# A change to a kernel

A Trainium2 kernel in raw Bass. Each change is traced through the code before it is run; then its result is given, and at the end why.

## The inputs

From the reference program:

~~~python
D_MODEL = 1024
BATCH = 1
SEQ = 256
DEPTH = 1
A_HEADS = 8
A_HEAD_DIM = 64
A_WIDTH = A_HEADS * A_HEAD_DIM
DILATED_PATTERNS = ((128, 1), (512, 4), (2048, 16))
BAND_BLOCK = 128
B_HEADS = 4
QK_NOPE_DIM = 128
QK_ROPE_DIM = 64
QK_HEAD_DIM = QK_NOPE_DIM + QK_ROPE_DIM
V_HEAD_DIM = 128
Q_LORA_RANK = 256
KV_LORA_RANK = 256
B_WIDTH = B_HEADS * V_HEAD_DIM
ROPE_THETA = 10000.0
Q_BLOCK = 128
MIX_WIDTH = A_WIDTH + B_WIDTH
IN_PROJ_WIDTH = 3 * A_WIDTH + Q_LORA_RANK + KV_LORA_RANK + QK_ROPE_DIM
NUM_BUCKETS = 32
MAX_DISTANCE = 2048
N_EXPERTS = 32
TOP_K = 4
D_FF = D_MODEL
SWIGLU_LIMIT = 7.0
SWIGLU_ALPHA = 1.702
EXPERT_BLOCK = 256
RMS_EPS = 1e-6
kernel_name = 'hybrid_dilated_mla_moe_block'
_drawn_inputs = setup_inputs
def setup_inputs(seed: int = 0) -> dict:
    key = jax.random.key(seed)
    ks = jax.random.split(key, 20)
    f32 = jnp.float32
    def nrm(k, shape, scale):
        return jax.random.normal(k, shape, f32) * scale
    def gain(k, shape):
        return 1.0 + 0.02 * jax.random.normal(k, shape, f32)
    L = DEPTH
    return {
        'x': nrm(ks[0], (BATCH, SEQ, D_MODEL), 1.0),
        'attn_norm_g': gain(ks[1], (L, D_MODEL)),
        'w_in': nrm(ks[2], (L, D_MODEL, IN_PROJ_WIDTH), D_MODEL ** -0.5),
        'a_q_norm_g': gain(ks[3], (L, A_HEAD_DIM)),
        'a_k_norm_g': gain(ks[4], (L, A_HEAD_DIM)),
        'rel_bias': nrm(ks[5], (NUM_BUCKETS, A_HEADS), 0.5),
        'q_a_norm_g': gain(ks[6], (L, Q_LORA_RANK)),
        'w_q_b': nrm(ks[7], (L, Q_LORA_RANK, B_HEADS * QK_HEAD_DIM), Q_LORA_RANK ** -0.5),
        'kv_a_norm_g': gain(ks[8], (L, KV_LORA_RANK)),
        'w_kv_b': nrm(ks[9], (L, KV_LORA_RANK, B_HEADS * (QK_NOPE_DIM + V_HEAD_DIM)), KV_LORA_RANK ** -0.5),
        'b_q_norm_g': gain(ks[10], (L, QK_HEAD_DIM)),
        'b_k_norm_g': gain(ks[11], (L, QK_HEAD_DIM)),
        'w_out': nrm(ks[12], (L, MIX_WIDTH, D_MODEL), MIX_WIDTH ** -0.5),
        'ffn_norm_g': gain(ks[13], (L, D_MODEL)),
        'router_w': nrm(ks[14], (L, D_MODEL, N_EXPERTS), D_MODEL ** -0.5),
        'router_b': nrm(ks[15], (L, N_EXPERTS), 0.01),
        'w_gate_up': nrm(ks[16], (L, N_EXPERTS, D_MODEL, 2 * D_FF), D_MODEL ** -0.5),
        'b_gate_up': nrm(ks[17], (L, N_EXPERTS, 2 * D_FF), 0.02),
        'w_down': nrm(ks[18], (L, N_EXPERTS, D_FF, D_MODEL), D_FF ** -0.5),
        'b_down': nrm(ks[19], (L, N_EXPERTS, D_MODEL), 0.02),
    }
def setup_inputs(seed=0):
    import zlib
    import numpy as np
    out = dict(_drawn_inputs(seed))
    spreads = {}
    factors = {'attn_norm_g': 3.108,
     'a_q_norm_g': 2.935,
     'a_k_norm_g': 6.662,
     'q_a_norm_g': 4.427,
     'b_q_norm_g': 3.984,
     'b_k_norm_g': 4.424,
     'b_gate_up': 5.194,
     'b_down': 21.341,
     'kv_a_norm_g': 3.209,
     'ffn_norm_g': 2.863,
     'router_b': 10.185}
    for name, (base, spread) in spreads.items():
        noise = np.random.default_rng([zlib.crc32(name.encode()), seed]).standard_normal(out[name].shape)
        drawn = base * np.exp(spread * noise) if base else spread * noise
        out[name] = jnp.asarray(drawn.astype(out[name].dtype))
    for name, factor in factors.items():
        out[name] = (out[name] * factor).astype(out[name].dtype)
    return out
~~~

## The kernel

This version passes the check below. Parts that the changes do not touch are left out, as marked.

~~~python
from contextlib import ExitStack
import numpy as np
# ... lines 3 to 8 stand in the diff
AX = mybir.AxisListType.X
P = 128
SEQ, D = 256, 1024
TT = SEQ // P
KD = D // P
HALF = 512
A_HEADS, A_DIM, A_WIDTH = 8, 64, 512
B_HEADS, NOPE, ROPE, V_DIM = 4, 128, 64, 128
QK_DIM = NOPE + ROPE
LORA = 256
# ... lines 19 to 21 left out
EXPERTS, TOP_K, FF = 32, 4, 1024
LIMIT, ALPHA = 7.0, 1.702
EPS = 1e-6
BUCKETS, MAX_DIST = 32, 2048
NEG = -1e30
LOW = -3e38
SLOT = 64
MAX_MORE = 16
# ... lines 30 to 36 stand in the diff
    before = np.triu(np.ones((P, P), np.float32), 1)
    ones = np.ones((P, P), np.float32)
    q, k = np.arange(P)[:, None], np.arange(P)[None, :]
    causal = np.concatenate([np.zeros((P, P)), np.where(k <= q, 0.0, NEG)], 1).astype(np.float32)
    inv = (np.float32(10000.0) ** (-np.arange(0, ROPE, 2, dtype=np.float32) / np.float32(ROPE))).astype(np.float32)
    ang = np.arange(SEQ, dtype=np.float32)[:, None] * inv[None, :]
    cos, sin = np.cos(ang).astype(np.float32), np.sin(ang).astype(np.float32)
    cc = np.concatenate([cos, cos], 1).reshape(TT, P, ROPE).transpose(1, 0, 2).reshape(P, TT * ROPE)
# ... lines 45 to 51 stand in the diff
    log_b = half + (np.log(df / half) / np.float32(np.log(MAX_DIST / half)) * half).astype(np.int32)
    bucket = np.where(d < half, np.maximum(d, 0), np.minimum(log_b, BUCKETS - 1))
    count = sum(((d >= 0) & (d <= w) & (d % r == 0)).astype(np.float32) for w, r in ((128, 1), (512, 4), (2048, 16)))
    onehot = (bucket[None, :] == np.arange(BUCKETS)[:, None]).astype(np.float32)
# ... lines 56 to 62 stand in the diff
        assert len(set(self.names)) == len(self.names)
    def at(self, name):
        return self.names.index(name) + 1
    def done(self, name, instruction):
        assert self.names[self.next] == name, (self.names[self.next], name)
        self.next += 1
        instruction.then_inc(self.sem, 1)
def layer_kernel(nc, x, attn_norm_g, w_in, a_q_norm_g, a_k_norm_g, rel_bias, q_a_norm_g, w_q_b, kv_a_norm_g,
                 w_kv_b, b_q_norm_g, b_k_norm_g, w_out, ffn_norm_g, router_w, router_b, w_gate_up, b_gate_up,
                 w_down, b_down, c_all, c_rel, out):
    with ExitStack() as ctx:
        def sb(name, shape, dt=F32):
            return ctx.enter_context(nc.sbuf_tensor(name, shape, dt))
        def sem(name):
            return ctx.enter_context(nc.semaphore(name))
        ring = sb("ring", [P, 2 * KD * 2 * FF])
        dring = sb("dring", [P, KD * D])
        GU = [ring[:, b * KD * 2 * FF:(b + 1) * KD * 2 * FF].rearrange("p (k n) -> p k n", k=KD) for b in range(2)]
# ... lines 81 to 90 stand in the diff
        gq_rope = sb("gq_rope", [P, ROPE])
        gk_rope = sb("gk_rope", [P, ROPE])
# ... lines 93 to 98 stand in the diff
        rs1 = short[:, 768:1024].rearrange("p (h r) -> p h r", h=B_HEADS)
# ... lines 100 to 102 left out
        slot_e = sb("slot_e", [1, SLOTS], I32)
        turns = sb("turns", [1, 2], I32)
        dram_bias = nc.dram_tensor("dram_bias", (A_HEADS, P, 384), F32)
        def cut(t, at, n):
            return t[:, at:at + n]
        c0 = 0
        ident = cut(ca, c0, P); c0 += P
        iota = cut(ca, c0, 64); c0 += 64
        before = cut(ca, c0, P); c0 += P
        ones = cut(ca, c0, P); c0 += P
        causal = cut(ca, c0, 2 * P); c0 += 2 * P
        cos2 = cut(ca, c0, TT * ROPE).rearrange("p (t r) -> p t r", t=TT); c0 += TT * ROPE
# ... lines 115 to 120 stand in the diff
        def chunks_of(g, chunks=NCHUNK, groups=GROUPS):
# ... lines 122 to 139 left out
        bias_a = tcut(A_HEADS * SEQ).rearrange("p (h t) -> p h t", h=A_HEADS)
# ... lines 141 to 160 left out
        s0 = 0
# ... lines 162 to 165 left out
        r_x, r_2 = scut(TT), scut(TT)
# ... lines 167 to 174 left out
        g_den = scut(TT)
# ... lines 176 to 182 stand in the diff
            r0 += n
            return rt[:, r0 - n:r0]
        pos = rcut(TT * EXPERTS).rearrange("p (t e) -> p t e", t=TT)
        gate = rcut(TT * EXPERTS).rearrange("p (t e) -> p t e", t=TT)
        slot_first = rcut(SLOTS)
        rel_pos = [rcut(TT) for _ in range(2)]
        slot_gate = [rcut(TT) for _ in range(2)]
        R = sqw
# ... lines 191 to 196 left out
        table_in = R[0:EXPERTS, 320:320 + 3 * MORE]
        tdist = R[0:EXPERTS, 400:400 + MORE]
# ... lines 199 to 212 stand in the diff
        y_banks = bank[4:8]
        y_acc = [y_banks[0:2], y_banks[2:4]]
        jobs = [("gA", "dve", "gA")]
# ... lines 216 to 237 left out
        jobs += [(f"hT{t}{g}", "dve", f"hT{t}{g}") for t, g in ((0, 0), (1, 0), (0, 1))]
# ... lines 239 to 249 stand in the diff
                     + ["pK0", "pK1"]
# ... lines 251 to 253 left out
                     + [f"{n}{t}" for t in range(2) for n in ("tnk", "trq", "trk", "tak")]
# ... lines 255 to 260 stand in the diff
                    + [f"{n}{t}" for t in range(2) for n in ("sumq", "rq", "sumk", "addk", "rk", "sumA", "rAq", "rAk", "nscale", "kpe", "kscale")]
                    + [f"{n}{t}" for t in range(2) for n in ("tnq", "taq")]
# ... lines 263 to 268 stand in the diff
                    + ["posr0", "pos0", "posr1", "pos1", "sel00", "sel01", "cnt", "x1", "x2", "x3"]
# ... lines 270 to 273 left out
        POOL = Steps(pool_steps,
# ... lines 275 to 306 stand in the diff
        @block.sync
        def _(sp):
            w_rows = w_in[0].rearrange("(k p) n -> p k n", p=P)
            w_out_rows = w_out[0].rearrange("(k p) n -> p k n", p=P)
            sp.dma_start(xs[:, 0, :], x[0, 0:P, :]).then_inc(ld["x0"], 16)
            sp.dma_start(ca[:, 0:P], c_all[:, 0:P]).then_inc(ld["ident"], 16)
            sp.dma_start(xs[:, 1, :], x[0, P:SEQ, :]).then_inc(ld["x1"], 16)
            for k in range(0, KD, KD // 2):
                sp.dma_start(w_c[:, k:k + KD // 2], w_rows[:, k:k + KD // 2, C_COL:C_COL + 512]).then_inc(ld[f"wC{2 * k // KD}"], 16)
            sp.dma_start(w_kpe, w_rows[:, :, KPE_COL:KPE_COL + ROPE]).then_inc(ld["wE"], 16)
            for k in range(0, KD, KD // 2):
                sp.dma_start(w_k[:, k:k + KD // 2], w_rows[:, k:k + KD // 2, 512:1024]).then_inc(ld[f"wK{2 * k // KD}"], 16)
            sp.dma_start(ca[:, P:], c_all[:, P:]).then_inc(ld["const"], 16)
# ... lines 320 to 323 left out
            sp.wait_ge(dve_steps, DVE.at("rel"))
            sp.dma_start(dram_bias[:, :, :], rel_rev.unsqueeze(1).to_broadcast([A_HEADS, P, 384])).then_inc(st_bias, 16)
            sp.dma_start(w_out_sb[0], w_out_rows[:, :, 0:HALF]).then_inc(ld["wout0"], 16)
            sp.wait_ge(st_bias, 16)
            sp.dma_start(bias_a, bass.AP(dram_bias, P - 1, [[384 - 1, P], [P * 384, A_HEADS], [1, SEQ]])).then_inc(ld["bias_a"], 16)
            sp.dma_start(w_out_sb[1], w_out_rows[:, :, HALF:D]).then_inc(ld["wout1"], 16)
# ... lines 330 to 384 left out
        def _(pe):
            def begin(name):
                n = job_at[name]
                if n >= 8:
                    _, engine, step = jobs[n - 8]
                    if engine == "dve":
                        pe.wait_ge(dve_steps, DVE.at(step))
                    else:
                        pe.wait_ge(act_steps, ACTS.at(step))
                return bank[n % 8]
# ... lines 395 to 521 left out
            def logits(t):
                b = begin(f"lg{t}")
                for k in range(KD):
                    if k % 4 == 0:
                        pe.wait_ge(dve_steps, DVE.at(f"hT{t}{k // 4}"))
# ... lines 527 to 538 left out
            pe.wait_ge(dve_steps, DVE.at("mask0"))
# ... lines 540 to 542 left out
            pe.wait_ge(dve_steps, DVE.at("mask1"))
            PE.done("rank1", nc.tensor.matmul(b[:, 0:EXPERTS], before, mask[:, 1, :], start=False, stop=True))
# ... lines 545 to 555 stand in the diff
                    for h in range(2):
                        last = nc.tensor.matmul(y_acc[t][h][:, :], GT[:, t * P:(t + 1) * P], y_sb[:, h, :],
# ... lines 558 to 629 stand in the diff
            def own(name):
                act.wait_ge(act_steps, ACTS.at(name))
            act.dma_start(gr_a[:, :], attn_norm_g[0].rearrange("(k p) -> k p", p=P)).then_inc(ld["g_attn"], 16)
            for at, g, n in ((0, ffn_norm_g, 8), (8, q_a_norm_g, 2), (10, kv_a_norm_g, 2)):
                act.dma_start(gr[at:at + n, :], g[0].rearrange("(k p) -> k p", p=P)).then_inc(ld["gains"], 16)
            for at, g in ((12, a_q_norm_g), (13, a_k_norm_g)):
                act.dma_start(gr[at:at + 1, :].rearrange("p (h n) -> p h n", h=2),
                              g[0:1, :].unsqueeze(1).to_broadcast([1, 2, A_DIM])).then_inc(ld["gains"], 16)
            for at, g in ((14, b_q_norm_g), (15, b_k_norm_g)):
                act.dma_start(gr[at:at + 1, :], g[0:1, 0:NOPE]).then_inc(ld["gains"], 16)
            act.dma_start(gq_rope[:, :], b_q_norm_g[0:1, NOPE:QK_DIM].to_broadcast([P, ROPE])).then_inc(ld["gains"], 16)
            act.dma_start(gk_rope[:, :], b_k_norm_g[0:1, NOPE:QK_DIM].to_broadcast([P, ROPE])).then_inc(ld["gains"], 16)
            act.dma_start(rel_tab, c_rel[:, :]).then_inc(ld["rel"], 16)
            act.dma_start(rel_sb, rel_bias[:, :]).then_inc(ld["rel"], 16)
            act.dma_start(router_bias[:, :], router_b[0:1, :].to_broadcast([P, EXPERTS])).then_inc(ld["small"], 16)
# ... lines 645 to 649 left out
            def scaled(name, o, n, r):
                act.wait_ge(pe_steps, PE.at(name))
                ACTS.done(name, nc.scalar.activation(o, bank[job_at[name] % 8][:, 0:n], ACT.Copy, scale=r))
            for t in range(TT):
# ... lines 654 to 657 left out
                for g, n in ((0, "sqc"), (1, "sqc_b")):
                    ACTS.done(f"{n}{t}", nc.scalar.activation(sq[:, 0:LORA], pr[:, t, C_COL + g * LORA:C_COL + (g + 1) * LORA], ACT.Square,
                                                              scale=float(LORA) ** -0.5, accum_out=r_c[:, t, g:g + 1]))
# ... lines 661 to 665 left out
            for t in range(TT):
# ... lines 667 to 681 left out
                if t:
                    act.wait_ge(dve_steps, DVE.at(f"sumA{t - 1}"))
                ACTS.done(f"sqa{t}", nc.scalar.activation(sq[:, 0:1024], pr[:, t, 0:1024], ACT.Square))
            scaled("pV0", pr[:, 0, 1024:1536], 512, r_x[:, 0:1])
            def copied(name, o, i):
                act.wait_ge(pe_steps, PE.at(name))
# ... lines 688 to 690 left out
            act.wait_ge(ld["bias_a"], 16)
# ... lines 692 to 697 left out
            for t in range(TT):
                act.wait_ge(dve_steps, DVE.at(f"max{t}"))
# ... lines 700 to 703 left out
            for g in range(0, 6, 2):
                copied(f"P1{g}", probT1[g], bank[job_at[f"P1{g}"] % 8][:, :])
# ... lines 706 to 714 stand in the diff
                ACTS.done(f"sq2_{t}{g}", nc.scalar.activation(hn[:, t, half], xs[:, t, half], ACT.Square, scale=float(D) ** -0.5,
                                                              accum_out=ss_2[:, t, g:g + 1]))
# ... lines 717 to 723 stand in the diff
            square(1, 1)
            normalise(1)
            for t in range(TT):
# ... lines 727 to 745 stand in the diff
                    last.then_inc(y_ready, 1)
        @block.vector
        def _(dve):
            V = nc.vector
            def own(name):
                dve.wait_ge(dve_steps, DVE.at(name))
            def ps(name, rows=P):
                dve.wait_ge(pe_steps, PE.at(name))
                return bank[job_at[name] % 8][0:rows, :]
# ... lines 755 to 765 left out
            for t in range(TT):
                dve.wait_ge(act_steps, ACTS.at(f"sqx{t}"))
# ... lines 768 to 843 left out
            def mean2(t):
                dve.wait_ge(act_steps, ACTS.at(f"sq2_{t}1"))
# ... lines 846 to 848 left out
            def logits(t):
                src = ps(f"lg{t}")
                dve.wait_ge(pool_steps, POOL.at(f"p2{t}"))
                DVE.done(f"lg{t}", V.scalar_tensor_tensor(lg[:, t, 0:EXPERTS], src[:, 0:EXPERTS], r_2[:, t:t + 1], router_bias[:, :],
                                                          ALU.mult, ALU.add))
            def choose(t):
# ... lines 855 to 859 left out
                own(f"top{t}")
# ... lines 861 to 870 stand in the diff
            mean2(0)
# ... lines 872 to 884 left out
            for t in range(TT):
                src = ps(f"rank{t}")
                DVE.done(f"posr{t}", V.scalar_tensor_tensor(pos[:, t, :], src[:, 0:EXPERTS], 1.0, mask[:, t, :], ALU.add, ALU.mult))
                own(f"posr{t}")
# ... lines 889 to 895 stand in the diff
            DVE.done("x1", V.tensor_scalar(extra[0:E], cnt[0:E], float(SLOT), None, ALU.is_gt))
# ... lines 897 to 900 left out
            for t in range(TT):
                dve.wait_ge(act_steps, ACTS.at(f"exp{t}"))
# ... lines 903 to 905 left out
                own(f"gden{t}")
# ... lines 907 to 913 stand in the diff
            DVE.done("tge", V.tensor_scalar(tlow, tdist, 0.0, None, ALU.is_ge))
# ... lines 915 to 917 left out
            own("tA")
# ... lines 919 to 925 stand in the diff
                    if engine == "act":
                        dve.wait_ge(act_steps, ACTS.at(step))
# ... lines 928 to 934 stand in the diff
            DVE.done("turns_less", V.tensor_scalar(turns[0:1, 1:2], pairs[0:1], float(EXPERTS // 2 - 1), None, ALU.add))
            DVE.done("turns", V.tensor_scalar(turns[0:1, 0:1], pairs[0:1], float(EXPERTS // 2), None, ALU.add))
            DVE.done("slots_e", V.tensor_copy(slot_e[0:1, EXPERTS:SLOTS], table[0:1, 2 * MORE:3 * MORE]))
            DVE.done("main_e", V.tensor_copy(slot_e[0:1, 0:EXPERTS], expert_id[0:1, :]))
# ... lines 939 to 960 stand in the diff
                    dve.wait_ge(gate_ready, n + 1)
                    dve.wait_ge(up_ready, n + 1)
# ... lines 963 to 971 stand in the diff
                    V.tensor_tensor(y_out[:, t, h * HALF:(h + 1) * HALF], y_acc[t][h][:, :], xs[:, t, h * HALF:(h + 1) * HALF],
                                    ALU.add).then_inc(out_ready, 1)
        @block.gpsimd
        def _(pool):
            G = nc.gpsimd
            def own(name):
                pool.wait_ge(pool_steps, POOL.at(name))
# ... lines 979 to 984 left out
            def root(name, r, n, made):
                pool.wait_ge(dve_steps, DVE.at(made))
                POOL.done(name, G.tensor_tensor(r, r, minus_half[:, :].to_broadcast([P, n]), ALU.pow))
# ... lines 988 to 994 left out
            pool.wait_ge(ld["gains"], 16 * GAIN_DMAS)
            for t in range(TT):
                k = k_rot[:, t, :]
                pool.wait_ge(act_steps, ACTS.at(f"pE{t}"))
# ... lines 999 to 1003 left out
            for t in range(TT):
                q = sq[:, 1024 + t * 512:1280 + t * 512].rearrange("p (h r) -> p h r", h=4)
                pool.wait_ge(act_steps, ACTS.at(f"qbb{t}"))
# ... lines 1007 to 1012 left out
                root(f"pq{t}", r_q[:, t, :], 4, f"rq{t}")
# ... lines 1014 to 1038 stand in the diff
    import numpy as _np
# ... lines 1040 to 1043 left out
    c_all, c_rel = constants()
# ... lines 1045 to 1056 left out
~~~

## The check

Each version is built for the chip and then run in the instruction-level simulator with its race detector on. The run must end, and the outputs must be finite and agree with the reference within bounds. A version can fail by a data race, a semaphore race, a deadlock, NaN or inf, wrong values, a read of memory that it has not written, or a refusal by the build. The simulator fills memory that was never written with NaN and refuses most reads of bytes that still belong to an earlier tile.

## Change 1, to the kernel above

~~~diff
--- before.py
+++ after.py
@@ -3,6 +3,7 @@
 import concourse.bass as bass
 from concourse import mybir
 F32 = mybir.dt.float32
+BF16 = mybir.dt.bfloat16
 I32 = mybir.dt.int32
 ALU = mybir.AluOpType
 ACT = mybir.ActivationFunctionType
@@ -30,7 +31,7 @@
 MORE = MAX_MORE + 2
 SLOTS = EXPERTS + MORE
 GAIN_DMAS = 9
-NCHUNK, DCHUNK = 8, 4
+NCHUNK, DCHUNK = 4, 2
 def constants():
     eye = np.eye(P, dtype=np.float32)
     iota = np.tile(np.arange(64, dtype=np.float32), (P, 1))
@@ -45,7 +46,8 @@
     ss = np.concatenate([-sin, sin], 1).reshape(TT, P, ROPE).transpose(1, 0, 2).reshape(P, TT * ROPE)
     row = np.arange(P, dtype=np.float32)[:, None]
     slot_expert = np.tile(np.arange(EXPERTS, dtype=np.float32), (P, 1))
-    c_all = np.concatenate([eye, iota, before, ones, causal, cc, ss, row, slot_expert], 1)
+    eye3 = np.tile(np.eye(EXPERTS, dtype=np.float32), (4, 1))
+    c_all = np.concatenate([eye, iota, before, ones, causal, cc, ss, row, slot_expert, eye3], 1)
     d = 255 - np.arange(384)
     df = np.maximum(d, 1).astype(np.float32)
     half = BUCKETS // 2
@@ -56,7 +58,7 @@
     lnc = np.where(count > 0, np.log(np.maximum(count, 1)), NEG).astype(np.float32)
     c_rel = np.concatenate([onehot, np.tile(lnc, (BUCKETS, 1))], 1)
     return np.ascontiguousarray(c_all, np.float32), np.ascontiguousarray(c_rel, np.float32)
-C_ALL_W = P + 64 + P + P + 2 * P + TT * ROPE * 2 + 1 + EXPERTS
+C_ALL_W = P + 64 + P + P + 2 * P + TT * ROPE * 2 + 1 + 2 * EXPERTS
 class Steps:
     def __init__(self, sem, names):
         self.sem, self.names, self.next = sem, list(names), 0
@@ -81,10 +83,10 @@
         DN = dring[:, :].rearrange("p (k n) -> p k n", k=KD)
         xs = sb("xs", [P, TT, D])
         hn = sb("hn", [P, TT, D])
-        mt = sb("mt", [P, 7040])
+        mt = sb("mt", [P, 7168])
         ca = sb("ca", [P, C_ALL_W])
-        st = sb("st", [P, 256])
-        rt = sb("rt", [P, 320])
+        st = sb("st", [P, 128])
+        rt = sb("rt", [P, 192])
         gains = sb("gains", [P, 24])
         gr_a = sb("gr_a", [8, P])
         gr = sb("gr", [16, P])
@@ -93,6 +95,8 @@
         router_bias = sb("router_bias", [P, EXPERTS])
         sqw = sb("sqw", [P, 1280])
         k_rot = sb("k_rot", [P, TT, ROPE])
+        ffn_gain_pk = sb("ffn_gain_pk", [P, KD])
+        onehot = sb("onehot", [P, 2, SLOT], BF16)
         short = sb("short", [P, KD * ROPE + 2 * B_HEADS * ROPE])
         w_kpe = short[:, 0:512].rearrange("p (k n) -> p k n", k=KD)
         rs0 = short[:, 512:768].rearrange("p (h r) -> p h r", h=B_HEADS)
@@ -115,6 +119,7 @@
         sin2 = cut(ca, c0, TT * ROPE).rearrange("p (t r) -> p t r", t=TT); c0 += TT * ROPE
         row_id = cut(ca, c0, 1); c0 += 1
         expert_id = cut(ca, c0, EXPERTS); c0 += EXPERTS
+        eye3 = cut(ca, c0, EXPERTS); c0 += EXPERTS
         assert c0 == C_ALL_W
         GROUPS = 4
         GROUP = KD * 2 * FF // GROUPS
@@ -176,7 +181,7 @@
         n_m1 = scut(TT)
         gain_a, gain_b = scut(1), scut(1)
         cnt, extra, cum = scut(1), scut(1), scut(1)
-        assert s0 <= 256
+        assert s0 <= 128
         r0 = 0
         def rcut(n):
             nonlocal r0
@@ -199,14 +204,15 @@
         tlow = R[0:EXPERTS, 440:440 + MORE]
         table = R[:, 480:480 + 3 * MORE]
         pairs = R[:, 560:561]
-        xeT = [mt[:, 0:512], mt[:, 512:1024]]
-        g_sb, u_sb, h_sb = mt[:, 1024:1536], mt[:, 1536:2048], mt[:, 2048:2560]
+        PAIR = 2 * SLOT
+        xeT = mt[:, 0:1024].rearrange("p (k j) -> p k j", k=KD)
+        g_sb, u_sb, s_sb = mt[:, 1024:1536], mt[:, 1536:2048], mt[:, 2048:2560]
         hT = mt[:, 2560:3072]
-        GT = mt[:, 4608:4864]
-        sel = [mt[:, 4096 + 128 * b:4224 + 128 * b].rearrange("p (t j) -> p t j", t=TT) for b in range(2)]
-        selG = mt[:, 4352:4608].rearrange("p (t b j) -> p t b j", t=TT, b=2)
-        onehot = [mt[:, 4864 + 64 * b:4928 + 64 * b] for b in range(2)]
-        b_gu = mt[:, 4992:7040]
+        sel = mt[:, 3072:3328].rearrange("p (t j) -> p t j", t=TT)
+        selG = mt[:, 3328:3584].rearrange("p (t j) -> p t j", t=TT)
+        GT = mt[:, 3584:3840]
+        bias_rest = mt[0:3 * EXPERTS, 4096:6144]
+        b_gu = mt[:, 6144:7168].bitcast(BF16)
         y_out = xs
         bank = [ctx.enter_context(nc.psum_tensor(f"bank{i}", [P, HALF], F32)) for i in range(8)]
         ps_gate, ps_up, ps_a, ps_b = bank[0:4]
@@ -239,11 +245,11 @@
         jobs += [("oP11", "dve", "oP11"), ("lg0", "dve", "lg0"), ("hT11", "dve", "hT11"), ("lg1", "dve", "lg1")]
         jobs += [("rank0", "dve", "posr0"), ("rank1", "dve", "posr1"), ("cnt", "dve", "cnt")]
         jobs += [("y_zero2", "", ""), ("y_zero3", "", "")]
-        jobs += [("gather0", "", ""), ("cum", "dve", "cum"), ("table", "dve", "table"), ("gateT", "", "")]
         job_at = {n: i for i, (n, _, _) in enumerate(jobs)}
         assert bank[job_at["y_zero2"] % 8] is y_banks[2]
+        cum_bank, gate_bank, table_bank = bank[0], bank[1], bank[0]
         pe_steps, dve_steps, act_steps, pool_steps = sem("pe_steps"), sem("dve_steps"), sem("act_steps"), sem("pool_steps")
-        PE = Steps(pe_steps, [n for n, _, _ in jobs if n not in ("y_zero2", "y_zero3", "gather0")])
+        PE = Steps(pe_steps, [n for n, _, _ in jobs if n not in ("y_zero2", "y_zero3")] + ["cum", "table", "gateT"])
         ACTS = Steps(act_steps,
                      ["sqx0", "sqx1"]
                      + [f"{n}{t}" for t in range(2) for n in ("pC", "pE", "sqc", "sqc_b", "sqe")]
@@ -255,6 +261,7 @@
                      + [f"e{t}{h}" for t in range(2) for h in range(12)] + ["pV1"]
                      + [f"P1{g}" for g in range(0, 6, 2)]
                      + [f"mT{t}{g}" for t in range(2) for g in range(2)]
+                     + ["bias_hi", "bias_mid1", "bias_mid2", "bias_low"]
                      + ["sq2_00", "sq2_10", "sq2_01", "hn0", "sq2_11", "hn1", "exp0", "exp1"])
         DVE = Steps(dve_steps,
                     ["gA", "xT00", "xT01", "xT10", "xT11", "rx0", "rx1", "rc0", "rc1", "gB", "ga", "gb", "cT0", "cT1", "rel"]
@@ -263,6 +270,7 @@
                     + [x for n, (t, hs) in heads_of.items() if t == 0 for x in [f"{n}{h}" for h in hs]] + ["max0"]
                     + [x for n, (t, hs) in heads_of.items() if t == 1 for x in [f"{n}{h}" for h in hs]] + ["max1"]
                     + ["rden0", "P00", "P01", "P02", "vA0", "vB0", "rden1", "P11", "P13", "P15", "vA1", "vB1"]
+                    + ["bias_rest1", "bias_rest2"]
                     + ["oP00", "oP10", "oP01", "r20", "hT00", "hT10", "hT01", "oP11", "r21", "low", "low4", "first0", "lg0", "hT11"]
                     + [f"{n}0" for n in ("max8_", "top", "nm1_", "rep", "mask")] + ["lg1"]
                     + [f"{n}1" for n in ("max8_", "top", "nm1_", "rep", "mask")]
@@ -275,32 +283,31 @@
                      ["half", "px0", "px1", "pc0", "pc1"]
                      + [f"{n}{t}" for t in range(2) for n in ("gk", "kc", "ks1", "ks2", "kadd")]
                      + [f"{n}{t}" for t in range(2) for n in ("gq", "qc", "qs1", "qs2", "qadd", "pq", "pk", "pa")]
-                     + ["zero_y", "zero_b", "zero_G", "onehot0", "p20", "p21"])
+                     + ["zero_y", "p20", "p21", "zero_G"])
         ld = {n: sem("ld_" + n) for n in ("x0", "x1", "g_attn", "gains", "ident", "const", "wC0", "wC1", "wE", "wK0", "wK1", "wQ", "wV", "lora", "rel", "small", "wout0", "wout1",
-                                          "bias_a", "b_gu", "b_dn")}
+                                          "bias_a", "b_gu", "b_dn", "gain_pk")}
         st_bias = sem("st_bias")
         st_out = sem("st_out")
         gu_loaded = [[sem(f"gu_loaded{b}{c}") for c in range(NCHUNK)] for b in range(2)]
         dn_loaded = [sem(f"dn_loaded{c}") for c in range(DCHUNK)]
         gu_used, dn_used = sem("gu_used"), sem("dn_used")
-        select_steps, sel_ready = sem("select_steps"), sem("sel_ready")
+        select_steps, sel_ready, onehot_ready = sem("select_steps"), sem("sel_ready"), sem("onehot_ready")
         xet_done, xet_ready = sem("xet_done"), sem("xet_ready")
         gt_done, gt_ready = sem("gt_done"), sem("gt_ready")
         gate_ready, up_ready, upgate_ready = sem("gate_ready"), sem("up_ready"), sem("upgate_ready")
         sig_ready, h_ready = sem("sig_ready"), sem("h_ready")
         t_done, hT_ready = sem("t_done"), sem("hT_ready")
         y_ready, y_final, out_ready = sem("y_ready"), sem("y_final"), sem("out_ready")
-        SEL_OPS = 3
+        SEL_OPS = 4
         def fill(t, c):
             return t[:, c * (KD // NCHUNK):(c + 1) * (KD // NCHUNK), :]
         def gu_dram(e, c):
-            rows = D // NCHUNK
             w = w_gate_up[e] if isinstance(e, int) else w_gate_up[bass.ds(e, 1)].rearrange("a d f -> (a d) f")
-            return w[c * rows:(c + 1) * rows, :].rearrange("(k p) f -> p k f", p=P)
+            return w.rearrange("(p k) f -> p k f", k=KD)[:, c * (KD // NCHUNK):(c + 1) * (KD // NCHUNK), :]
         def dn_dram(e, c):
             rows = FF // DCHUNK
             w = w_down[e] if isinstance(e, int) else w_down[bass.ds(e, 1)].rearrange("a d f -> (a d) f")
-            return w[c * rows:(c + 1) * rows, :].rearrange("(k p) f -> p k f", p=P)
+            return w[c * rows:(c + 1) * rows, :].rearrange("(p k) f -> p k f", p=P)
         def dn_fill(c):
             return DN[:, c * (KD // DCHUNK):(c + 1) * (KD // DCHUNK), :]
         block = ctx.enter_context(nc.Block())
@@ -545,11 +552,11 @@
             b = begin("cnt")
             nc.tensor.matmul(b[0:EXPERTS, 0:1], mask[:, 0, :], ones[:, 0:1], start=True, stop=False)
             PE.done("cnt", nc.tensor.matmul(b[0:EXPERTS, 0:1], mask[:, 1, :], ones[:, 0:1], start=False, stop=True))
-            def gather(b, ps, blocks=range(KD)):
+            def gather(blocks=range(KD)):
                 for k in blocks:
+                    o = (ps_a if k < KD // 2 else ps_b)[:, (k % 4) * PAIR:(k % 4 + 1) * PAIR]
                     for t in range(TT):
-                        last = nc.tensor.matmul(ps[:, k * SLOT:(k + 1) * SLOT], hn[:, t, k * P:(k + 1) * P], sel[b][:, t, :],
-                                                start=t == 0, stop=t == TT - 1)
+                        last = nc.tensor.matmul(o, hn[:, t, k * P:(k + 1) * P], sel[:, t, :], start=t == 0, stop=t == TT - 1)
                 return last
             def scatter(stop):
                 for t in range(TT):
@@ -558,72 +565,71 @@
                                                 start=False, stop=stop, skip_group_check=True)
                         if stop:
                             last.then_inc(y_final, 1)
-            slot0 = begin("gather0")
+            def add_bias(b):
+                for u, ps in enumerate((ps_gate, ps_up)):
+                    for h in range(2):
+                        nc.tensor.matmul(ps[64 * h:64 * h + 64, :], onehot[0:3 * EXPERTS, b, :],
+                                         b_gu[0:3 * EXPERTS, u * FF + h * HALF:u * FF + (h + 1) * HALF], start=False, stop=False)
             pe.wait_ge(dve_steps, DVE.at("sel01"))
             pe.wait_ge(act_steps, ACTS.at("hn1"))
-            gather(0, slot0, range(0, 2))
-            b = begin("cum")
+            gather(range(0, 2))
             pe.wait_ge(dve_steps, DVE.at("x3"))
-            PE.done("cum", nc.tensor.matmul(b[0:EXPERTS, 0:1], before[0:EXPERTS, 0:EXPERTS], extra[0:EXPERTS, :], start=True, stop=True))
-            gather(0, slot0, range(2, 5))
-            b = begin("table")
+            PE.done("cum", nc.tensor.matmul(cum_bank[0:EXPERTS, 0:1], before[0:EXPERTS, 0:EXPERTS], extra[0:EXPERTS, :], start=True, stop=True))
+            gather(range(2, 5))
             pe.wait_ge(dve_steps, DVE.at("tE"))
-            PE.done("table", nc.tensor.matmul(b[:, 0:3 * MORE], ones[0:EXPERTS, :], table_in, start=True, stop=True))
-            b = begin("gateT")
-            for t in range(TT):
-                last = nc.tensor.transpose(b[0:EXPERTS, t * P:(t + 1) * P], gate[:, t, :], ident)
+            PE.done("table", nc.tensor.matmul(table_bank[:, 0:3 * MORE], ones[0:EXPERTS, :], table_in, start=True, stop=True))
+            for t in range(TT):
+                last = nc.tensor.transpose(gate_bank[0:EXPERTS, t * P:(t + 1) * P], gate[:, t, :], ident)
             PE.done("gateT", last)
-            gather(0, slot0, range(5, KD)).then_inc(xet_done, 1)
+            gather(range(5, KD)).then_inc(xet_done, 1)
             pe.wait_ge(dve_steps, DVE.at("turns"))
             pe.wait_ge(ld["b_dn"], 16)
-            pe.wait_ge(pool_steps, POOL.at("onehot0"))
-            pe.wait_ge(ld["b_gu"], 16)
+            pe.wait_ge(act_steps, ACTS.at("bias_low"))
             n_turns = pe.value_load(turns[0:1, 0:1], min_val=EXPERTS // 2, max_val=(EXPERTS + MAX_MORE) // 2)
             with pe.Fori(0, n_turns) as i:
+                pe.wait_ge(xet_ready, i + 1)
                 for b in range(2):
                     n = i * 2 + b
-                    pe.wait_ge(xet_ready, n + 1)
                     for c in range(NCHUNK):
                         pe.wait_ge(gu_loaded[b][c], (i + 1) * 16)
                         for k in range(c * KD // NCHUNK, (c + 1) * KD // NCHUNK):
                             for u, ps in enumerate((ps_gate, ps_up)):
                                 for h in range(2):
-                                    last = nc.tensor.matmul(ps[64 * h:64 * h + 64, :], xeT[b][:, k * SLOT:(k + 1) * SLOT],
+                                    last = nc.tensor.matmul(ps[64 * h:64 * h + 64, :], xeT[:, k, b * SLOT:(b + 1) * SLOT],
                                                             GU[b][:, k, u * FF + h * HALF:u * FF + (h + 1) * HALF],
                                                             start=k == 0, stop=k == KD - 1)
                         last.then_inc(gu_used, 1)
                         if c == NCHUNK // 2 - 1:
-                            for u, ps in enumerate((ps_gate, ps_up)):
-                                for h in range(2):
-                                    nc.tensor.matmul(ps[64 * h:64 * h + 64, :], onehot[b], b_gu[:, u * FF + h * HALF:u * FF + (h + 1) * HALF],
-                                                     start=False, stop=False)
-                        if c == NCHUNK // 2 - 1 and b == 0:
-                            pe.wait_ge(y_ready, n + 1)
-                            scatter(False)
-                        if c == NCHUNK // 2 - 1 and b == 1:
-                            for t in range(TT):
-                                last = nc.tensor.transpose(ps_b[:, t * P:(t + 1) * P], selG[:, t].rearrange("p b j -> p (b j)"), ident)
-                            last.then_inc(gt_done, 1)
-                    pe.wait_ge(y_ready, n + 1)
-                    pe.wait_ge(sel_ready, n + 1)
-                    gather(1 - b, ps_a).then_inc(xet_done, 1)
+                            pe.wait_ge(onehot_ready, n + 1)
+                            add_bias(b)
+                    if b == 0:
+                        pe.wait_ge(y_ready, n + 1)
+                        scatter(False)
+                        for t in range(TT):
+                            last = nc.tensor.transpose(ps_b[:, t * P:(t + 1) * P], selG[:, t, :], ident)
+                        last.then_inc(gt_done, 1)
+                    else:
+                        pe.wait_ge(y_ready, n + 1)
+                        pe.wait_ge(gt_ready, i + 1)
+                        pe.wait_ge(sel_ready, i + 1)
+                        gather().then_inc(xet_done, 1)
                     pe.wait_ge(h_ready, n + 1)
-                    if b == 1:
-                        pe.wait_ge(gt_ready, i + 1)
                     for c in range(4):
-                        last = nc.tensor.transpose(ps_b[:, c * P:(c + 1) * P], h_sb[:, c * P:(c + 1) * P], ident)
+                        last = nc.tensor.transpose(ps_gate[:, c * P:(c + 1) * P], g_sb[:, c * P:(c + 1) * P], ident)
                     last.then_inc(t_done, 1)
                     pe.wait_ge(hT_ready, n + 1)
-                    pe.wait_ge(xet_ready, n + 2)
+                    if b == 1:
+                        pe.wait_ge(xet_ready, i + 2)
                     for c in range(DCHUNK):
                         pe.wait_ge(dn_loaded[c], (n + 1) * 16)
-                        for k in range(c * KD // DCHUNK, (c + 1) * KD // DCHUNK):
-                            o = (k % 4) * P + (k // 4) * SLOT
+                        for k in range(4):
+                            o = k * P + c * SLOT
                             for h in range(2):
-                                last = nc.tensor.matmul(ps_a[64 * h:64 * h + 64, :], hT[:, o:o + SLOT], DN[:, k, h * HALF:(h + 1) * HALF],
-                                                        start=k == 0, stop=k == KD - 1)
+                                last = nc.tensor.matmul(ps_a[64 * h:64 * h + 64, :], hT[:, o:o + SLOT], DN[:, c * 4 + k, h * HALF:(h + 1) * HALF],
+                                                        start=c == 0 and k == 0, stop=c == DCHUNK - 1 and k == 3)
                         last.then_inc(dn_used, 1)
             pe.wait_ge(y_ready, n_turns * 2 + 1)
+            pe.wait_ge(gt_ready, n_turns)
             scatter(True)
         @block.scalar
         def _(act):
@@ -706,9 +712,22 @@
             for t in range(TT):
                 for g in range(2):
                     copied(f"mT{t}{g}", mixT[:, 4 * g:4 * g + 4, t * P:(t + 1) * P], of(f"mT{t}{g}"))
-            act.wait_ge(pool_steps, POOL.at("zero_b"))
-            act.dma_start(b_gu[0:EXPERTS, :], b_gate_up[0]).then_inc(ld["b_gu"], 16)
+            act.wait_ge(pe_steps, PE.at("mT11"))
+            act.wait_ge(pool_steps, POOL.at("zero_y"))
+            for q in range(3):
+                act.dma_start(bias_rest[q * EXPERTS:(q + 1) * EXPERTS, :], b_gate_up[0]).then_inc(ld["b_gu"], 16)
             act.dma_start(short[0:EXPERTS, :], b_down[0]).then_inc(ld["b_dn"], 16)
+            act.dma_start(ffn_gain_pk[:, :], ffn_norm_g[0].rearrange("(p k) -> p k", k=KD)).then_inc(ld["gain_pk"], 16)
+            def bias_part(name, q0, q1):
+                rows = slice(q0 * EXPERTS, q1 * EXPERTS)
+                ACTS.done(name, nc.scalar.activation(b_gu[rows, :], bias_rest[rows, :], ACT.Copy))
+            act.wait_ge(ld["b_gu"], 48)
+            bias_part("bias_hi", 0, 3)
+            act.wait_ge(dve_steps, DVE.at("bias_rest1"))
+            bias_part("bias_mid1", 1, 2)
+            bias_part("bias_mid2", 2, 3)
+            act.wait_ge(dve_steps, DVE.at("bias_rest2"))
+            bias_part("bias_low", 2, 3)
             def square(t, g):
                 act.wait_ge(dve_steps, DVE.at(f"oP{t}{g}"))
                 half = slice(g * HALF, (g + 1) * HALF)
@@ -717,7 +736,8 @@
             def normalise(t):
                 own(f"sq2_{t}1")
                 act.wait_ge(pool_steps, POOL.at(f"p2{t}"))
-                ACTS.done(f"hn{t}", nc.scalar.activation(hn[:, t, :], xs[:, t, :], ACT.Copy, scale=r_2[:, t:t + 1]))
+                ACTS.done(f"hn{t}", nc.scalar.activation(hn[:, t, :].rearrange("p (k q) -> p k q", k=KD), xs[:, t, :].rearrange("p (q k) -> p k q", k=KD),
+                                                         ACT.Copy, scale=r_2[:, t:t + 1]))
             for t, g in ((0, 0), (1, 0), (0, 1)):
                 square(t, g)
             normalise(0)
@@ -727,19 +747,20 @@
                 act.wait_ge(dve_steps, DVE.at(f"nm1_{t}"))
                 ACTS.done(f"exp{t}", nc.scalar.activation(ex[:, t, :], lg[:, t, 0:EXPERTS], ACT.Exp, bias=n_m1[:, t:t + 1]))
             act.wait_ge(pe_steps, PE.at("gateT"))
-            nc.scalar.activation(GT[0:EXPERTS, :], bank[job_at["gateT"] % 8][0:EXPERTS, 0:SEQ], ACT.Copy).then_inc(y_ready, 1)
+            act.wait_ge(pool_steps, POOL.at("zero_G"))
+            nc.scalar.activation(GT[0:EXPERTS, :], gate_bank[0:EXPERTS, 0:SEQ], ACT.Copy).then_inc(y_ready, 1)
             act.wait_ge(dve_steps, DVE.at("turns"))
             n_turns = act.value_load(turns[0:1, 0:1], min_val=EXPERTS // 2, max_val=(EXPERTS + MAX_MORE) // 2)
             with act.Fori(0, n_turns) as i:
                 for b in range(2):
                     n = i * 2 + b
-                    if b == 1:
+                    act.wait_ge(gate_ready, n + 1)
+                    nc.scalar.activation(s_sb, g_sb, ACT.Sigmoid, scale=ALPHA).then_inc(sig_ready, 1)
+                    act.wait_ge(t_done, n + 1)
+                    nc.scalar.activation(hT, ps_gate[:, :], ACT.Copy).then_inc(hT_ready, 1)
+                    if b == 0:
                         act.wait_ge(gt_done, i + 1)
                         nc.scalar.activation(GT, ps_b[:, 0:SEQ], ACT.Copy).then_inc(gt_ready, 1)
-                    act.wait_ge(gate_ready, n + 1)
-                    nc.scalar.activation(h_sb, g_sb, ACT.Sigmoid, scale=ALPHA).then_inc(sig_ready, 1)
-                    act.wait_ge(t_done, n + 1)
-                    nc.scalar.activation(hT, ps_b[:, :], ACT.Copy).then_inc(hT_ready, 1)
                     act.wait_ge(dn_used, (n + 1) * DCHUNK)
                     for h in range(2):
                         last = nc.scalar.activation(y_sb[64 * b:64 * b + 64, h, :], ps_a[64 * h:64 * h + 64, :], ACT.Copy)
@@ -861,10 +882,18 @@
                 DVE.done(f"rep{t}", V.match_replace(rep[:, t, 0:36], top4[:, t, :], lg[:, t, 0:36], -LOW))
                 own(f"rep{t}")
                 DVE.done(f"mask{t}", V.tensor_tensor(mask[:, t, :], rep[:, t, 0:EXPERTS], lg[:, t, 0:EXPERTS], ALU.not_equal))
-            ffn_gain = gains[:, 8:16].unsqueeze(2).to_broadcast([P, KD, SLOT])
-            def take_tokens(b, ps):
-                V.tensor_tensor(xeT[b].rearrange("p (k j) -> p k j", k=KD), ps[:, :].rearrange("p (k j) -> p k j", k=KD),
-                                ffn_gain, ALU.mult).then_inc(xet_ready, 1)
+            def take_tokens():
+                for k0, ps in ((0, ps_a), (4, ps_b)):
+                    last = V.tensor_tensor(xeT[:, k0:k0 + 4, :], ps[:, :].rearrange("p (k j) -> p k j", k=4),
+                                           ffn_gain_pk[:, k0:k0 + 4].unsqueeze(2).to_broadcast([P, 4, PAIR]), ALU.mult)
+                last.then_inc(xet_ready, 1)
+            def bias_minus(name, q0, q1):
+                rows = slice(q0 * EXPERTS, q1 * EXPERTS)
+                DVE.done(name, V.tensor_tensor(bias_rest[rows, :], bias_rest[rows, :], b_gu[rows, :], ALU.subtract))
+            dve.wait_ge(act_steps, ACTS.at("bias_hi"))
+            bias_minus("bias_rest1", 0, 3)
+            dve.wait_ge(act_steps, ACTS.at("bias_mid2"))
+            bias_minus("bias_rest2", 2, 3)
             residual(0, 0)
             residual(1, 0)
             residual(0, 1)
@@ -889,7 +918,9 @@
                 DVE.done(f"pos{t}", V.tensor_scalar(pos[:, t, :], pos[:, t, :], -1.0, None, ALU.add))
             own("pos1")
             for t in range(TT):
-                DVE.done(f"sel0{t}", V.tensor_scalar(sel[0][:, t, :], iota, pos[:, t, 0:1], None, ALU.is_equal))
+                for b in range(2):
+                    last = V.tensor_scalar(sel[:, t, b * SLOT:(b + 1) * SLOT], iota, pos[:, t, b:b + 1], None, ALU.is_equal)
+                DVE.done(f"sel0{t}", last)
             E = EXPERTS
             DVE.done("cnt", V.tensor_copy(cnt[0:E], ps("cnt", E)[:, 0:1]))
             own("cnt")
@@ -907,7 +938,8 @@
                 DVE.done(f"grd{t}", V.reciprocal(g_den[:, t:t + 1], g_den[:, t:t + 1]))
                 own(f"grd{t}")
                 DVE.done(f"gate{t}", V.tensor_scalar(gate[:, t, :], ex[:, t, :], g_den[:, t:t + 1], None, ALU.mult))
-            DVE.done("cum", V.tensor_copy(cum[0:E], ps("cum", E)[:, 0:1]))
+            dve.wait_ge(pe_steps, PE.at("cum"))
+            DVE.done("cum", V.tensor_copy(cum[0:E], cum_bank[0:E, 0:1]))
             own("cum")
             DVE.done("td", V.tensor_scalar(tdist, iota[0:E, 0:MORE], cum[0:E], None, ALU.subtract))
             own("td")
@@ -919,7 +951,10 @@
             DVE.done("tR", V.scalar_tensor_tensor(table_in[:, MORE:2 * MORE], tdist, 1.0, table_in[:, 0:MORE], ALU.add, ALU.mult))
             DVE.done("tE", V.tensor_scalar(table_in[:, 2 * MORE:3 * MORE], table_in[:, 0:MORE], row_id[0:E], None, ALU.mult))
             for t in range(TT):
-                DVE.done(f"selG{t}", V.tensor_scalar(selG[:, t, 0, :], iota, pos[:, t, 0:1], gate[:, t, 0:1], ALU.is_equal, ALU.mult))
+                for b in range(2):
+                    last = V.tensor_scalar(selG[:, t, b * SLOT:(b + 1) * SLOT], iota, pos[:, t, b:b + 1], gate[:, t, b:b + 1],
+                                           ALU.is_equal, ALU.mult)
+                DVE.done(f"selG{t}", last)
             for n in range(4):
                 if n >= 2:
                     _, engine, step = jobs[job_at[f"y_zero{n}"] - 8]
@@ -928,7 +963,8 @@
                     else:
                         own(step)
                 DVE.done(f"y_zero{n}", V.memset(y_banks[n][:, :], 0.0))
-            DVE.done("table", V.tensor_copy(table, ps("table")[:, 0:3 * MORE]))
+            dve.wait_ge(pe_steps, PE.at("table"))
+            DVE.done("table", V.tensor_copy(table, table_bank[:, 0:3 * MORE]))
             own("table")
             DVE.done("pairsum", V.tensor_reduce(pairs[0:1], table[0:1, 0:MORE].rearrange("p (s two) -> p two s", two=2)[:, 0, :], AX, ALU.add))
             own("pairsum")
@@ -939,22 +975,20 @@
             DVE.done("first_m", V.tensor_scalar(slot_first[:, EXPERTS:SLOTS], table[:, 0:MORE], -8.0 * SLOT, 8.0 * SLOT, ALU.mult, ALU.add))
             own("first_m")
             DVE.done("first", V.scalar_tensor_tensor(slot_first[:, EXPERTS:SLOTS], table[:, MORE:2 * MORE], float(SLOT), slot_first[:, EXPERTS:SLOTS], ALU.mult, ALU.add))
-            def select(b, steps, pair_read=None):
-                dve.wait_ge(select_steps, steps)
-                if pair_read is not None:
-                    dve.wait_ge(gt_done, pair_read)
+            def select():
                 for t in range(TT):
-                    V.tensor_scalar(sel[b][:, t, :], iota, rel_pos[b][:, t:t + 1], None, ALU.is_equal)
-                    last = V.tensor_scalar(selG[:, t, b, :], iota, rel_pos[b][:, t:t + 1], slot_gate[b][:, t:t + 1],
-                                           ALU.is_equal, ALU.mult)
+                    for b in range(2):
+                        V.tensor_scalar(sel[:, t, b * SLOT:(b + 1) * SLOT], iota, rel_pos[b][:, t:t + 1], None, ALU.is_equal)
+                        last = V.tensor_scalar(selG[:, t, b * SLOT:(b + 1) * SLOT], iota, rel_pos[b][:, t:t + 1], slot_gate[b][:, t:t + 1],
+                                               ALU.is_equal, ALU.mult)
                 last.then_inc(sel_ready, 1)
             dve.wait_ge(xet_done, 1)
-            take_tokens(0, bank[job_at["gather0"] % 8])
+            dve.wait_ge(ld["gain_pk"], 16)
+            take_tokens()
             n_turns = dve.value_load(turns[0:1, 0:1], min_val=EXPERTS // 2, max_val=(EXPERTS + MAX_MORE) // 2)
             with dve.Fori(0, n_turns) as i:
                 for b in range(2):
                     n = i * 2 + b
-                    select(1 - b, (n + 1) * SEL_OPS, pair_read=i + 1 if b == 1 else None)
                     dve.wait_ge(gu_used, (n + 1) * NCHUNK)
                     V.tensor_scalar(g_sb, ps_gate[:, :], LIMIT, None, ALU.min).then_inc(gate_ready, 1)
                     V.tensor_scalar(u_sb, ps_up[:, :], LIMIT, -LIMIT, ALU.min, ALU.max).then_inc(up_ready, 1)
@@ -963,9 +997,15 @@
                     V.scalar_tensor_tensor(u_sb, u_sb, 1.0, g_sb, ALU.add, ALU.mult).then_inc(upgate_ready, 1)
                     dve.wait_ge(upgate_ready, n + 1)
                     dve.wait_ge(sig_ready, n + 1)
-                    V.tensor_tensor(h_sb, h_sb, u_sb, ALU.mult).then_inc(h_ready, 1)
-                    dve.wait_ge(xet_done, n + 2)
-                    take_tokens(1 - b, ps_a)
+                    V.tensor_tensor(g_sb.rearrange("p (c q) -> p c q", c=4), s_sb.rearrange("p (q c) -> p c q", c=4),
+                                    u_sb.rearrange("p (q c) -> p c q", c=4), ALU.mult).then_inc(h_ready, 1)
+                    if b == 0:
+                        dve.wait_ge(select_steps, (i + 1) * SEL_OPS)
+                        dve.wait_ge(gt_done, i + 1)
+                        select()
+                    else:
+                        dve.wait_ge(xet_done, i + 2)
+                        take_tokens()
             for t in range(TT):
                 for h in range(2):
                     dve.wait_ge(y_final, 2 * t + h + 1)
@@ -1014,25 +1054,30 @@
                 root(f"pk{t}", r_k[:, t, :], 4, f"rk{t}")
                 root(f"pa{t}", r_a[:, t, :], 16, f"rAk{t}")
             POOL.done("zero_y", G.memset(short[:, :], 0.0))
-            pool.wait_ge(pe_steps, PE.at("mT11"))
-            POOL.done("zero_b", G.memset(b_gu, 0.0))
+            for b in range(2):
+                G.tensor_copy(onehot[:, b, :], eye3[:, b:b + 1].to_broadcast([P, SLOT])).then_inc(onehot_ready, 1)
+            for t in range(TT):
+                root(f"p2{t}", r_2[:, t:t + 1], 1, f"r2{t}")
+            pool.wait_ge(pe_steps, PE.at("oP11"))
             POOL.done("zero_G", G.memset(GT, 0.0))
-            POOL.done("onehot0", G.tensor_copy(onehot[0], ident[:, 0:1].to_broadcast([P, SLOT])))
-            for t in range(TT):
-                root(f"p2{t}", r_2[:, t:t + 1], 1, f"r2{t}")
+            def slot_expert(n):
+                return pool.value_load(slot_e[0:1, bass.ds(n, 1)], min_val=0, max_val=EXPERTS - 1)
             def select(b, n):
-                e = pool.value_load(slot_e[0:1, bass.ds(n, 1)], min_val=0, max_val=EXPERTS - 1)
+                e = slot_expert(n)
                 first = slot_first[:, bass.ds(n, 1)]
                 G.tensor_tensor(rel_pos[b].unsqueeze(2), pos[:, :, bass.ds(e, 1)], first.unsqueeze(1).to_broadcast([P, TT, 1]),
                                 ALU.subtract).then_inc(select_steps, 1)
                 G.tensor_copy(slot_gate[b].unsqueeze(2), gate[:, :, bass.ds(e, 1)]).then_inc(select_steps, 1)
-                G.tensor_copy(onehot[b], ident[:, bass.ds(e, 1)].to_broadcast([P, SLOT])).then_inc(select_steps, 1)
             pool.wait_ge(dve_steps, DVE.at("first"))
             n_turns = pool.value_load(turns[0:1, 0:1], min_val=EXPERTS // 2, max_val=(EXPERTS + MAX_MORE) // 2)
             with pool.Fori(0, n_turns) as i:
+                pool.wait_ge(xet_done, i + 1)
                 for b in range(2):
-                    pool.wait_ge(xet_done, i * 2 + b + 1)
-                    select(1 - b, i * 2 + b + 1)
+                    select(b, i * 2 + (b + 2))
+                for b in range(2):
+                    e = slot_expert(i * 2 + (b + 2))
+                    pool.wait_ge(gu_used, i * (2 * NCHUNK) + (b + 1) * NCHUNK)
+                    G.tensor_copy(onehot[:, b, :], eye3[:, bass.ds(e, 1)].to_broadcast([P, SLOT])).then_inc(onehot_ready, 1)
 _INS = ['x', 'attn_norm_g', 'w_in', 'a_q_norm_g', 'a_k_norm_g', 'rel_bias', 'q_a_norm_g', 'w_q_b', 'kv_a_norm_g', 'w_kv_b',
         'b_q_norm_g', 'b_k_norm_g', 'w_out', 'ffn_norm_g', 'router_w', 'router_b', 'w_gate_up', 'b_gate_up', 'w_down', 'b_down']
 def kernel(**inputs):
~~~

### Trace

1. Hunks in order.
- Constants: `BF16`; `NCHUNK, DCHUNK = 4, 2`; `eye3` added to `c_all`, `C_ALL_W` +32.
- SBUF: `mt` 7168, `st` 128, `rt` 192; new `ffn_gain_pk`, bf16 `onehot [P, 2, 64]`; `assert s0 <= 128`.
- `mt` map: `xeT` 0:1024, `s_sb` 2048:2560, `sel` 3072:3328, `selG` 3328:3584, `GT` 3584:3840, `bias_rest` 4096:6144 (96 rows), bf16 `b_gu` 6144:7168.
- Jobs `gather0`, `cum`, `table`, `gateT` removed; `cum_bank, gate_bank, table_bank = bank[0], bank[1], bank[0]`; step lists, `onehot_ready`, `gain_pk`, `SEL_OPS = 4`.
- `gu_dram` becomes `(p k)`; the `dn_dram` return line reads `(k p) f -> p k f` on both sides.
- PE: paired gather into `ps_a`/`ps_b`, `add_bias`, h transposes into `ps_gate`, new down indices.
- ACT: bias split, permuted `hn`, `zero_G` wait, loop reordered.
- DVE: `take_tokens`, `bias_minus`, paired select, permuted h into `g_sb`.
- Pool: `onehot` copies, `zero_G` moved, selects per pair.

2. Sizes. `rt` holds 64 + 64 + 50 + 4 + 4 = 186 ≤ 192. Slot index `i * 2 + (b + 2)` peaks at 46 + 3 = 49 < `SLOTS` = 50. `b_gu` is 1024 words = 2048 bf16, matching 2·FF. The `scut` total and the attention-phase tenants of `mt[:, 4096:]` are in lines left out.

3. Removed `begin` waits. The assert puts `y_zero2` on bank 6, so `cnt` is on bank 5, `rank1` 4, `rank0` 3, `lg1` 2, `hT11` 1, `lg0` 0. Are banks 0 to 3 drained before the new writes? Their readers are DVE steps `lg0`, `hT11`, `lg1`, `posr0`, all listed before `sel01`, and PE opens with `pe.wait_ge(dve_steps, DVE.at("sel01"))`. `table` reuses bank 0 after the wait on `tE`, which follows `own("cum")`. The loop's first `ps_gate` write follows the wait on `turns`, which follows `own("table")`. Bank 0 is closed.

4. Bank 1. ACT reads `gate_bank[0:EXPERTS, 0:SEQ]` into `GT` and increments `y_ready` to 1. `ps_up` is also bank 1. At i = 0, b = 0, PE writes `ps_up[0:64, :]` after waits on `turns`, `b_dn`, `bias_low`, `xet_ready ≥ 1` and `gu_loaded[0][0]`. `pe.wait_ge(y_ready, n + 1)` comes only after all four chunks. Does another printed wait cover the copy? `bias_low` precedes it on ACT, and the last printed DVE wait on ACT before `turns` is `exp{t}`, also earlier. The Trainium skill, "PSUM — Partial Sum Buffer", says two engines on one bank and quadrant at once raise a collision. No printed line orders the pair. The waits ahead of the `gu_loaded` DMAs on SP are left out. For an overlap, the single ACT copy would have to outlast three gather blocks, `take_tokens` and the `turns` chain. This hazard depends on the schedule and stays open.

5. Gate/up layout. `hn` position k·128 + q takes `xs` column q·8 + k. The gather of block k therefore puts feature 8p + k on partition p. `gu_dram` with `(p k) f -> p k f, k=KD` gives `GU[p, k]` = row 8p + k. `ffn_gain_pk[p, k]` = gain[8p + k], read after `dve.wait_ge(ld["gain_pk"], 16)`. All three agree.

6. Bias split. Three DMAs bring `b_gu` to 48. `bias_hi` rounds rows 0:96 and `bias_rest1` subtracts. `bias_mid1` and `bias_mid2` recast rows 32:64 and 64:96, `bias_rest2` subtracts on 64:96, and `bias_low` recasts them. Each hop has a cross-engine wait. Both DVE inputs start on the same partition. `eye3[:, e]` is 1 at rows e, 32 + e and 64 + e, so the 96-row matmul sums hi, mid and low. PE reads `b_gu` after the wait on `bias_low`. `short[0:32]` is loaded after the wait on `zero_y`.

7. `onehot_ready` is 2 before the loop, serving n = 0 and 1. Pool rewrites `onehot[:, 0]` in trip 0 at `gu_used ≥ 4`. That increment sits on chunk 3, after `add_bias` at c = 1. The Trainium skill, "TensorE: Matmul & The Clock Gate", says matmuls complete in program order. The count becomes 3 for n = 2, and trip i gives 2i + 3 and 2i + 4. The overwrite is ordered.

8. Loop, trips 0 and 1 and the last.
- `select_steps`: 2 selects × 2 increments = 4 = `SEL_OPS`.
- Pool's trip 1 waits `xet_done ≥ 2`, which follows `sel_ready ≥ 1`, so `rel_pos` has been read.
- DVE rewrites `selG` after `gt_done ≥ i + 1`.
- The b = 1 gather into `ps_a`/`ps_b` waits `y_ready ≥ n + 1` and `gt_ready ≥ i + 1`. The b = 1 down matmuls wait `xet_ready ≥ i + 2`.
- The write to `g_sb` follows `sig_ready`, and the `ps_gate` transposes follow `h_ready`. The next gate matmuls follow `hT_ready`.
- At b = 0, ACT's order sigmoid, `hT`, `GT` matches PE, which posts `gt_done` before waiting `h_ready`.
- After T trips `y_ready` = 2T + 1 and `gt_ready` = T, so both final waits are met.
- `GT` rows 32:128 are zeroed by `zero_G`, which ACT awaits before `y_ready` reaches 1.

No cycle appears.

9. Down layout. The output `g_sb` viewed as `p (c q) -> p c q` takes inputs viewed as `p (q c) -> p c q`, so column c·128 + q holds feature 4q + c of its half. The transpose of block k puts feature 4q + k on partition q, half 0 in columns 0:64 and half 1 in 64:128. `o = k * P + c * SLOT` thus supplies feature 512c + 4p + k on partition p. Does `DN[:, c * 4 + k]` hold that row? `dn_dram` slices rows 512c:512c + 512 with `(k p) f -> p k f, p=P`, so `DN[p, 4c + k]` = row 512c + 128k + p. For c = 0, k = 1, p = 0, the activation is feature 1 and the weight is row 128. For k = 0, p = 1, feature 4 meets row 1. They coincide only where 4p + k = 128k + p, that is 3p = 127k, giving (p, k) = (0, 0) and (127, 3). Every expert's down projection contracts activations against the wrong rows of `w_down`. The values stay finite, the shapes are legal and every byte read has been written.

10. Ranking. Step 9 is certain on every schedule and rests wholly on printed lines; it corrupts the expert contribution of all 256 tokens. Step 4 comes earlier in the program, but it is a possible fault, and part of the relevant waits are left out. If the detector flags it, the run stops with a data race first. The certain fault ranks higher: the forecast is finite outputs that miss the reference, with the bank 1 race as the close alternative.

Verdict before the run: it gives wrong values (chance of passing: 2 in 100).

### Result

The version failed with a data race.

~~~text
PsumBankConflict: PSUM bank conflict (core 0): PE WRITE(bank1) and the earlier Activation READ(bank1) both use PSUM bank 1, partitions 0-31, and nothing orders them: the earlier instruction is Activation instruction #103 and engine PE is only synchronized with Activation instructions through #102.
Prior Instruction I-1329 : ACT Activation wait:S[pool_steps]>=35 out=[dt.float32@mt_set+3584:[[7168, 32], [1, 256]]] in=[dt.float32@bank1_set:[[512, 32], [1, 256]], 0, 1, 0] func=ActivationFunctionType.Copy  update:S[y_ready]++1
Current Instruction I-970 :  PE Matmult out=[dt.float32@bank1_set:[[512, 64], [1, 512]]] in=[dt.float32@ring_set+1024:[[32768, 128], [1, 512]], dt.float32@mt_set:[[7168, 128], [1, 64]]] start_tensor_calc=True stop_tensor_calc=False tile_size=(128, 64) tile_position=(0, 0) 
~~~

## Trying a fix

Step 4 already found this. The message's ACT read I-1329 into `GT`, increment `y_ready`, is its bank 1 copy from `gate_bank`; PE write I-970 is the loop's first `ps_up` matmul. PE is synchronized with Activation only through #102, while the copy is #103. PE needs `y_ready` 1 before the loop.

~~~diff
--- before.py
+++ after.py
@@ -586,4 +586,5 @@
             pe.wait_ge(ld["b_dn"], 16)
             pe.wait_ge(act_steps, ACTS.at("bias_low"))
+            pe.wait_ge(y_ready, 1)
             n_turns = pe.value_load(turns[0:1, 0:1], min_val=EXPERTS // 2, max_val=(EXPERTS + MAX_MORE) // 2)
             with pe.Fori(0, n_turns) as i:
~~~

`y_ready` reaches 1 only when the `GT` copy ends, so every `ps_up` write now follows it. The copy needs `gateT` and `zero_G`, both independent of the loop, so no cycle arises, and no count or space changes. Step 9's wrong-rows claim is false: the change's `dn_dram` line reads `(p k)`, matching `hT`. A second fault would likely rest on left-out lines, such as earlier tenants of `mt`. A pass is favoured. Chance of passing: 88 in 100.

The patched version passed the check.

The run confirms that the wait closes the race and that the outputs agree with the reference, so the check found no second fault; the patched version was not run on a chip. The patch cures the fault. It also orders the first `ps_gate` matmuls, which use bank 0, after the `GT` copy. The race alone does not need the wait before the loop: one just ahead of the first `ps_up` matmul would order the pair too, but that version was not run.

## Why change 1 failed

The deciding rule comes from the message and from the Trainium skill, "PSUM — Partial Sum Buffer": two engines on one bank and quadrant need a semaphore between them.

In the kernel before the change, `gateT` fell on bank 3 (`ps_b`), whose first loop write followed `pe.wait_ge(y_ready, n + 1)`.

On a chip, by that page, an overlap raises a collision error and mostly gives the reader wrong data, and a late copy would read up-projection sums in place of gates; whether the timing overlaps there is not run.

The trace in hindsight. Step 4 named the exact pair, then discounted it: "This hazard depends on the schedule and stays open." It weighed whether the two would really overlap in time. The message's wording, "nothing orders them", shows that a missing order is enough, and step 4 had already written "No printed line orders the pair." Step 10 should have ranked it first, since the detector stops the run before outputs are compared.

Step 9 is refuted: the patched version adds only a wait and agrees with the reference, so there is no down-projection mismatch. The activation index 512c + 4p + k is right. The weight index came from a misread line. Step 1 says that the `dn_dram` return line reads `(k p) f -> p k f` "on both sides", but the diff's added line reads `(p k) f -> p k f`, which puts row 512c + 4p + k in `DN[p, 4c + k]`. Step 10 then called that fault "certain".

To carry over. When a change moves a PSUM result out of a rotating bank scheme into a fixed bank, find the next access to that bank by another engine and check that waits order it after the last reader, directly or through other engines. An unordered PE write and read by another engine on one bank and quadrant fail the race detector however unlikely the overlap in time.
